# A change to a kernel

A Trainium2 kernel in raw Bass. Each change is traced through the code before it is run; then its result is given, and at the end why.

## The inputs

From the reference program:

~~~python
D_MODEL = 1024
BATCH = 1
SEQ = 256
DEPTH = 1
CHUNK = 64
Q_BLOCK = 128
SB_HEAD_DIM = 64
SB_HEADS = (D_MODEL // 2) // SB_HEAD_DIM
SB_WIDTH = SB_HEADS * SB_HEAD_DIM
GLA_HEADS = 4
GLA_DV = (D_MODEL // 2) // GLA_HEADS
GLA_DK = GLA_DV // 2
GLA_VWIDTH = GLA_HEADS * GLA_DV
GLA_KWIDTH = GLA_HEADS * GLA_DK
GLA_GATE_RANK = 16
GLA_TAU = 16.0
MIX_WIDTH = SB_WIDTH + GLA_VWIDTH
D_FF = 2816
CONV_WIDTH = 3
N_MOD = 6
EPS = 1e-6
IN_SPLITS = (SB_WIDTH, SB_WIDTH, SB_WIDTH,
             GLA_KWIDTH, GLA_KWIDTH, GLA_VWIDTH,
             GLA_VWIDTH, GLA_GATE_RANK)
IN_WIDTH = sum(IN_SPLITS)
DEPTH_2 = 2
N_A = DEPTH_2 // 2
N_B = DEPTH_2 - N_A
N_MEM = 256
HEAD_DIM = 64
RWKV_HEADS = 12
RWKV_DIM = RWKV_HEADS * HEAD_DIM
MEM_HEADS = 4
MEM_DIM = MEM_HEADS * HEAD_DIM
MIX_WIDTH_2 = RWKV_DIM + MEM_DIM
DECAY_LORA = 64
AAA_LORA = 64
MV_LORA = 32
GATE_LORA = 128
RWKV_IN = 3 * RWKV_DIM + DECAY_LORA + AAA_LORA + GATE_LORA
A_IN = RWKV_IN + MEM_DIM
MLA_HEADS = 12
def setup_inputs(seed=0):
    out = dict(first_inputs(seed))
    for name, value in second_inputs(seed + 1).items():
        if name != "x":
            out[name + "_2"] = value
    return out
def setup_inputs(seed=0):
    import zlib
    import numpy as np
    out = dict(_drawn_inputs(seed))
    spreads = {}
    factors = {'g_gla_out': 4.715,
     'g_norm2': 2.838,
     'b_conv': 5.502,
     'mem_norm_g_2': 8.0,
     'a_decay_up_2': 3.223,
     'a_lnx_g_2': 5.925,
     'a_lnx_b_2': 4.498,
     'a_norm2_g_2': 3.463,
     'kv_norm_g_2': 8.0,
     'kv_latent_g_2': 8.0,
     'b_norm1_g_2': 8.0,
     'b_q_norm_g_2': 8.0,
     'b_norm2_g_2': 4.748,
     'final_norm_g_2': 2.854}
    for name, (base, spread) in spreads.items():
        noise = np.random.default_rng([zlib.crc32(name.encode()), seed]).standard_normal(out[name].shape)
        drawn = base * np.exp(spread * noise) if base else spread * noise
        out[name] = __import__('jax').numpy.asarray(drawn.astype(out[name].dtype))
    for name, factor in factors.items():
        out[name] = (out[name] * factor).astype(out[name].dtype)
    return out
~~~

## The kernel

This version passes the check below. Parts that the changes do not touch are left out, as marked.

~~~python
import itertools
import math
from contextlib import ExitStack
import numpy as np
import concourse.bass as bass
from concourse import mybir
F = mybir.dt.float32
R = mybir.dt.float32r
I32 = mybir.dt.int32
ALU = mybir.AluOpType
ACT = mybir.ActivationFunctionType
AX = mybir.AxisListType.X
P = 128
T = 256
# ... lines 15 to 17 left out
NSPLIT = 3
# ... lines 19 to 50 left out
def constants():
# ... lines 52 to 72 left out
    half = 16
    inv = (np.float32(10000.0) ** (-np.arange(half, dtype=np.float32) / np.float32(half))).astype(np.float32)
# ... lines 75 to 112 left out
class Sig:
    def __init__(self, sem, step=1):
        self.sem, self.step, self.now, self.value, self.final = sem, step, 0, {}, False
    def tick(self, key):
        self.now += self.step
        assert self.value.setdefault(key, self.now) == self.now, key
        return self.sem, self.step
    def at(self, key):
        return self.sem, self.value[key] if self.final else self.value.get(key, 1)
# ... lines 122 to 131 left out
MUL, ADD, SUB, MAX, MIN = ALU.mult, ALU.add, ALU.subtract, ALU.max, ALU.min
def build(nc, A, outs):
    ctx = ExitStack()
    with ctx:
        sigs = []
        def sig(name, step=1):
            s = Sig(ctx.enter_context(nc.semaphore(name)), step)
            sigs.append(s)
            return s
        def sb(name, shape, dt=F, scope=ctx, side=None):
            return scope.enter_context(nc.sbuf_tensor(name, shape, dt, side=side))
        d_par, d_con0, d_con, d_x = (sig(f"landed_{n}", 16) for n in ("par", "con0", "con", "x"))
        d_mem, d_wfg = [sig(f"landed_mem{i}", 16) for i in range(4)], sig("landed_wfg", 16)
        d_mkv0 = [sig(f"landed_mkv0_{i}", 16) for i in range(4)]
        d_mkv = [sig(f"landed_mkv{i}", 16) for i in range(1, 4)]
        d_up, d_pos, d_out = (sig(f"landed_{n}", 16) for n in ("up", "pos", "out"))
        d_raw = [sig(f"landed_raw{i}", 16) for i in range(NRAW)]
        hi_made, lo_made = sig("w_hi_made"), sig("w_lo_made")
        chunk_done = sig("chunk_multiplied")
        mkv_done = sig("memory_chunk_multiplied")
        ada_done = sig("ada_chunk_scaled")
        evac_a, evac_v = sig("evacuated_by_act"), sig("evacuated_by_dve")
        h_hi_made, h_lo_made = sig("h_hi_made"), sig("h_lo_made")
        x_made = sig("x_made")
        sq_a, sq_v = sig("square_by_act"), sig("square_added_by_dve")
        rs_p, rs_a = sig("mean_by_pe"), sig("rs_by_act")
        ub_v = sig("scaled_by_dve")
        misc_pool, misc_a, misc_v = sig("const_by_pool"), sig("const_by_act"), sig("const_by_dve")
        ada_p = sig("ada_summed_by_pe")
        mod_v, mod_a = sig("mod_by_dve"), sig("mod_by_act")
        sb_p, sb_a, sb_v = sig("stick_by_pe"), sig("stick_by_act"), sig("stick_by_dve")
# ... lines 163 to 169 stand in the diff
        at_p, at_a, at_v = sig("att_by_pe"), sig("att_by_act"), sig("att_by_dve")
        b_p, b_a, b_v = sig("mla_by_pe"), sig("mla_by_act"), sig("mla_by_dve")
        rope_a, rope_v = sig("rope_by_act"), sig("rope_by_dve")
        vec = sb("vec", [P, NVEC])
        con = sb("con", [P, NCON])
        raw = [sb(f"raw{i}", [P, SLOT]) for i in range(NRAW)]
        sb("pad_low", [P, 32])
        split = []
        for i, n in enumerate((0, 0, 0, 32, 32, 0)):
            if n:
                sb(f"pad_w{i}", [P, n])
            split.append(sb(f"whi{i}" if i < NSPLIT else f"wlo{i - NSPLIT}", [P, SLOT], R))
        hi_s, lo_s = split[0:NSPLIT], split[NSPLIT:2 * NSPLIT]
        X = sb("X", [P, 8, T])
# ... lines 184 to 188 left out
        h_hi = sb("h_hi", [P, 8, T], R, hx, "right")
        h_lo = sb("h_lo", [P, 8, T], R, hx, "right")
        ub = sb("ub", [P, 8, T])
        rs_t = sb("rs_t", [P, T])
        ssb = sb("ssb", [P, 3, T])
        adac = sb("adac", [P, 2, 2, P])
        masks = sb("masks", [P, 7, P], R)
# ... lines 196 to 208 left out
        bank = [two_banks[i // 2][:, 512 * (i % 2):512 * (i % 2) + 512] for i in range(8)]
# ... lines 210 to 217 left out
        def v2(b, n=2):
            return b[:, :].rearrange("p (a t) -> p a t", a=n)
# ... lines 220 to 225 left out
        def sp_chunk(sp, n):
            name, i = order[n]
            w = CHUNKS[name][1]
            if n >= NRAW:
                m = n - NRAW
                if order[m][0] == "ada":
                    sp.wait_ge(*ada_done.at(order[m][1]))
                else:
                    sp.wait_ge(*lo_made.at(split_k[order[m]]))
            sp.dma_start(raw[n % NRAW][:, 0:w], A[name][i]).then_inc(*d_raw[n % NRAW].tick(n))
# ... lines 236 to 241 left out
        def act_split(act, k):
# ... lines 243 to 249 left out
            if order[n] in ROTARY:
                for to, of in TWICE:
                    x = act.activation(by_128(hi_s[k % NSPLIT])[:, :, to], by_96(raw[n % NRAW])[:, :, of], ACT.Copy)
# ... lines 253 to 255 left out
        def dve_split(dve, k):
# ... lines 257 to 262 left out
            if order[n] in ROTARY:
                for to, of in TWICE:
                    x = dve.tensor_tensor(by_128(lo_s[s])[:, :, to], by_96(raw[n % NRAW])[:, :, of],
# ... lines 266 to 270 left out
        def pe_chunk(pe, name, i, b, xhi, xlo, nk, m=P, per=2, tok_major=False, first=None,
                     by_tile=(), run=8, beside=None):
            k = split_k[name, i]
            hi, lo = hi_s[k % NSPLIT], lo_s[k % NSPLIT]
# ... lines 275 to 277 left out
            if by_tile:
                for o, (n, kt) in enumerate(by_tile):
                    a, x = (lo if n == 1 else hi), (xlo if n == 2 else xhi)
# ... lines 281 to 284 left out
                    for j in range(n_j):
                        sp = o == len(by_tile) - 1 and j == n_j - 1
                        i_ = pe.matmul(b[0:m, j * T:(j + 1) * T], a[:, kt * step + j * m:kt * step + j * m + m],
                                       x[:, kt, :], start=o == 0 and j == 0, stop=sp)
                        if sp:
# ... lines 290 to 293 left out
            for n, (a, x) in enumerate(((hi, xhi), (lo, xhi), (hi, xlo))):
# ... lines 295 to 311 left out
                for j in range(n_j):
                    for kt in range(nk):
                        if first is not None and j == 0 and n != 1:
                            first(pe, n, kt)
                        st = n == 0 and j == 0 and kt == 0
                        sp = n == 2 and j == n_j - 1 and kt == nk - 1
                        if tok_major:
                            i_ = pe.matmul(b[:, j * m:(j + 1) * m], x[:, kt, j * P:j * P + P],
                                           a[:, kt * step:kt * step + m], start=st, stop=sp)
# ... lines 321 to 329 left out
        def done_at(name, i):
            return chunk_done.at(split_k[name, i])
# ... lines 332 to 339 left out
        def dve_square(dve, tag, kt):
            if 1 <= kt <= 6:
# ... lines 342 to 344 left out
                dve.tensor_tensor(ssb[:, 0, :], ssb[:, 0, :], ssb[:, 1, :], ADD).then_inc(*sq_v.tick((tag, kt)))
        def x2_buffer(j):
            return ub[:, j, :]
        def act_square_x2(act, kt):
# ... lines 349 to 351 left out
            act.activation(x2_buffer(j), X[:, kt, :], ACT.Square, scale=V("g_final", kt)).then_inc(*sq_a.tick(("x2", kt)))
        def dve_square_x2(dve, kt):
            if 1 <= kt <= 6:
# ... lines 355 to 357 left out
                dve.tensor_tensor(x2_buffer(0), x2_buffer(0), x2_buffer(1), ADD).then_inc(*sq_v.tick(("x2", kt)))
# ... lines 359 to 382 left out
        def dve_scale(dve, tag, kt, src, gains, rs):
            dve.scalar_tensor_tensor(out=ub[:, kt, :], in0=src[:, kt, :], scalar=gains[:, kt:kt + 1], in1=rs,
                                     op0=MUL, op1=MUL).then_inc(*ub_v.tick((tag, kt)))
        def act_shift(act, tag, shift):
            for kt in range(8):
                act.wait_ge(*ub_v.at((tag, kt)))
# ... lines 389 to 457 left out
        def dve_ada(dve, i):
# ... lines 459 to 488 left out
            dve.tensor_tensor(z[0], z[0], z[1], ADD).then_inc(*ada_done.tick(i))
# ... lines 490 to 499 left out
        def dve_mod(dve, o, n, plus, key):
# ... lines 501 to 505 left out
            x.then_inc(*mod_v.tick(key))
# ... lines 507 to 518 left out
        def dve_square8(dve, tag):
            q = squares[tag]
            dve.wait_ge(*sq_a.at((tag, 1)))
            dve.tensor_tensor(q[:, 0:4, :], q[:, 0:4, :], q[:, 4:8, :], ADD).then_inc(*sq_v.tick((tag, 0)))
            dve.wait_ge(*sq_v.at((tag, 0)))
            dve.tensor_tensor(q[:, 0:2, :], q[:, 0:2, :], q[:, 2:4, :], ADD).then_inc(*sq_v.tick((tag, 1)))
# ... lines 525 to 536 left out
        def pe_mkv(pe, c):
            w, b = mkv_w[c], bank[c % 2]
            if c == 0:
                turns = [(j, 2 * part + kt) for part in range(4) for j in range(2) for kt in range(2)]
            else:
                pe.wait_ge(*d_mkv[c - 1].at(0))
                turns = itertools.product(range(2), range(8))
# ... lines 544 to 560 left out
        def act_evac1(act, c):
            name, i = ONE[c]
            b = bank[c % 2]
            if name == "w_in" and i >= 10:
                g = gg[:, 2 * (i - 10):2 * (i - 10) + 2, :]
                act.wait_ge(*done_one(c))
                act.activation(g, v2(b), ACT.Exp, scale=-1.0).then_inc(*evac_a.tick((name, i, "exp")))
# ... lines 568 to 570 left out
                act.activation(g, g, ACT.Exp, scale=-1.0).then_inc(*evac_a.tick((name, i, "sig")))
# ... lines 572 to 592 left out
            act.activation(to, v2(b), ACT.Copy, scale=scale).then_inc(*evac_a.tick((name, i)))
        def dve_evac1(dve, c):
# ... lines 595 to 599 left out
            if name[:3] == "mkv":
                dve.wait_ge(*rs_a.at("mem"))
                to = mkA if name == "mkv_a" else mkB
                dve.tensor_tensor(to[:, :, :], v2(b), bc(rs_m, 2, T), MUL).then_inc(*evac_v.tick((name, i)))
            elif name == "w_gf":
                dve.tensor_copy(gf, b[0:16, 0:T]).then_inc(*evac_v.tick((name, i)))
            elif i == 7:
                dve.tensor_copy(gk[:, :, :], v2(b)).then_inc(*evac_v.tick((name, i)))
            else:
                g = gg[:, 2 * (i - 10):2 * (i - 10) + 2, :]
                dve.wait_ge(*evac_a.at((name, i, "sig")))
                dve.tensor_tensor(g, v2(b), g, MUL).then_inc(*evac_v.tick((name, i)))
# ... lines 612 to 656 left out
        def dve_z(dve, p):
            s = p % NW
            dve.wait_ge(*sb_a.at(("ln", p)))
            dve.scalar_tensor_tensor(out=sW[s][:, :, :], in0=zpair(p), scalar=0.0, in1=sW[s][:, :, :], op0=MAX,
                                     op1=ADD).then_inc(*sb_v.tick(("max", p)))
# ... lines 662 to 694 left out
        def dve_gate(dve):
            dve.wait_ge(*gla_p.at("gate"))
            for j in range(2):
                dve.tensor_scalar(g1[:, j, :], GA[:, j * T:j * T + T], V("b_fg2", j), None,
                                  ADD).then_inc(*gla_v.tick(("bias", j)))
# ... lines 700 to 709 left out
        def dve_scan(dve):
# ... lines 711 to 715 left out
            dve.tensor_tensor_scan(g2f, rmask[:, 0:512], g1f, 0.0, MUL, ADD).then_inc(*gla_v.tick("cum"))
# ... lines 717 to 751 left out
        def dve_kv(dve, p):
# ... lines 753 to 755 left out
            for c in range(4):
                src = (GA, GB)[c % 2][:, (c // 2) * 256:(c // 2) * 256 + 256]
                if c == 0:
                    dve.tensor_copy(S1[:, p, 0, :], src).then_inc(*gla_v.tick(("S", p, 0)))
                else:
                    dve.wait_ge(*gla_v.at(("S", p, c - 1)))
                    dve.scalar_tensor_tensor(out=S1[:, p, c, :], in0=S1[:, p, c - 1, :],
                                             scalar=gdec[:, p * 4 + c:p * 4 + c + 1], in1=src, op0=MUL,
                                             op1=ADD).then_inc(*gla_v.tick(("S", p, c)))
# ... lines 765 to 775 left out
        def dve_go(dve, par):
            dve.wait_ge(*gla_a.at(("sq", par)))
            dve.tensor_copy(og[:, par:4:2, :], v2((GA, GB)[par])).then_inc(*gla_v.tick(("og", par)))
        gsq = [g2, g1]
        def act_gsq(act, par):
            act.wait_ge(*gla_p.at("o"))
            act.activation(gsq[par][:, :, :], v2((GA, GB)[par]), ACT.Square).then_inc(*gla_a.tick(("sq", par)))
# ... lines 783 to 787 left out
        def act_grs(act, par):
            g = gsq[par][:, :, :]
            act.wait_ge(*gla_p.at(("sq", par)))
            act.activation(g, v2((GA, GB)[par]), ACT.Ln, bias=C("eps"), scale=1.0 / 128).then_inc(*gla_a.tick(("ln", par)))
# ... lines 792 to 828 left out
        def act_one(act):
# ... lines 830 to 845 left out
            act.wait_ge(*ub_v.at(("n1", 4)))
# ... lines 847 to 893 left out
        def dve_one(dve):
# ... lines 895 to 903 left out
            for kt in range(0, 8, 4):
                dve.tensor_tensor(ub[:, kt:kt + 4, :], X[:, kt:kt + 4, :], bc(rs_t[:, :], 4, T),
                                  MUL).then_inc(*ub_v.tick(("n1", kt)))
# ... lines 907 to 918 left out
            for kt in range(8):
# ... lines 920 to 922 left out
                dve.tensor_scalar(ub[:, kt, :], ub[:, kt, :], mod[:, 8 + kt:9 + kt], mod[:, kt:kt + 1], MUL,
                                  ADD).then_inc(*ub_v.tick(("h1", kt)))
                dve.wait_ge(*ub_v.at(("h1", kt)))
# ... lines 926 to 1051 left out
        GATE1, GATE2 = mod[:, 16:24], mod[:, 40:48]
# ... lines 1053 to 1065 left out
        def act_residual(act, name, then=None):
            for i in range(4):
                if i == 0 and name == "w_out":
                    act.wait_ge(*ada_p.at(17))
                if i == 3 and then is not None:
                    act.wait_ge(*done_at(name, 3))
                    for kt in range(8):
                        act_gain1(act, then[0], kt, X, then[1], x_made.at((name, kt)))
                for f in (2 * i, 2 * i + 1):
                    act.wait_ge(*x_made.at((name, f)))
                    act_square(act, name, f, X[:, f, :])
                if i < 3 or then is not None:
                    act_split(act, split_k[name, i] + 3)
        def act_residual_a(act):
            def squares(*fs):
                for f in fs:
                    act.wait_ge(*x_made.at(("a_out", f)))
                    act_square(act, "a_out", f, X[:, f, :])
# ... lines 1084 to 1087 left out
            act.wait_ge(*done_at("a_out", 3))
            for kt in range(8):
                act_gain1(act, "nf2", kt, X, V("a_g2", 0, 8), x_made.at(("a_out", kt)))
            squares(4, 5, 6, 7)
            act_split(act, split_k["a_out", 3] + 3)
        def dve_residual_a(dve):
            def tiles(i):
                dve.wait_ge(*done_at("a_out", i))
                for j in range(2):
                    f = 2 * i + j
                    dve.tensor_tensor(X[:, f, :], res_bank("a_out", i)[:, j * T:j * T + T], X[:, f, :],
                                      ADD).then_inc(*x_made.tick(("a_out", f)))
# ... lines 1100 to 1108 left out
            for kt in range(8):
                dve_gain1(dve, "nf2", kt, X, V("a_g2", 0, 8))
# ... lines 1111 to 1113 left out
        def dve_residual(dve, name, then=None):
            for i in range(4):
                dve.wait_ge(*done_at(name, i))
                for j in range(2):
                    f = 2 * i + j
                    src = res_bank(name, i)[:, j * T:j * T + T]
                    if name == "w_out":
                        dve.scalar_tensor_tensor(out=X[:, f, :], in0=src, scalar=GATE1[:, f:f + 1], in1=X[:, f, :],
                                                 op0=MUL, op1=ADD).then_inc(*x_made.tick((name, f)))
                    else:
                        dve.tensor_tensor(X[:, f, :], src, X[:, f, :], ADD).then_inc(*x_made.tick((name, f)))
                if i == 3 and then is not None:
                    for kt in range(8):
                        dve_gain1(dve, then[0], kt, X, then[1])
# ... lines 1128 to 1131 left out
                if name == "w_out" and i == 3:
                    dve_split(dve, split_k[name, 2] + 3)
                    return
                if name != "w_out" or i != 2:
                    dve_split(dve, split_k[name, i] + 3)
                else:
                    dve.wait_ge(*ada_p.at(19))
                    dve_mod(dve, 32, 8, True, "scale2")
                    dve_mod(dve, 24, 8, False, "shift2")
                    dve.wait_ge(*mod_v.at("scale2"))
                    dve.tensor_tensor(mod[:, 32:40], mod[:, 32:40], V("g_norm2", 0, 8), MUL).then_inc(*mod_v.tick("gain2"))
                    dve.wait_ge(*mod_v.at("gain2"))
        wait_bank = {"w_out": lambda pe, i: (wait_evac1(pe, N1 - 4 + i) if i > 1 else pe.wait_ge(*sb_a.at(("w", 2))))}
# ... lines 1145 to 1152 stand in the diff
        DOWN = {"w_up": "w_down", "a_gu": "a_down", "b_gu": "b_down"}
        BEFORE = {"w_up": "w_out", "a_gu": "a_out", "b_gu": "b_out"}
        GAIN = {"a_gu": "a_g2", "b_gu": "b_g2"}
        def pe_ffn(pe, tag, up):
            before = BEFORE[up]
            if up == "w_up":
                pe_spin(pe, bank[5], 3)
                pe_mean(pe, before, bank[4])
                pe_spin(pe, bank[5], 4)
            for i in range(22):
                b = bank[i % 4]
                if i < 4:
                    r = RBANK.get(before, (0, 1, 2, 3)).index(i)
                    pe.wait_ge(*x_made.at((before, 2 * r + 1)))
                elif up == "w_up":
# ... lines 1168 to 1173 left out
                    pe_ada(pe, 19 + i // 4)
                if i == 0 and up != "w_up":
                    pe_mean(pe, before, bank[4])
            down = DOWN[up]
            for f in range(8):
                b = bank[4 + f % 4]
                if f >= 4:
                    pe.wait_ge(*x_made.at(("down" + tag, f - 4)))
                elif f == 0:
                    pe.wait_ge(*rs_a.at(before))
                elif f == 3 and up == "w_up":
                    pe.wait_ge(*mod_v.at("gate2"))
                for half in range(2):
# ... lines 1187 to 1207 stand in the diff
            before = BEFORE[up]
            if up == "w_up":
                act_rs(act, before, bank[4])
                act_shift(act, "n" + tag, mod[:, 24:32])
                act_split(act, split_k["w_out", 3] + 3)
            for i in range(24):
                if i < 22:
                    b, z = bank[i % 4], u[i % NU]
                    if up == "w_up":
                        act.wait_ge(*done_at(up, i))
                        if i >= NU:
                            act.wait_ge(*m_lo_v.at((tag, i - NU)))
                        for j in range(2):
# ... lines 1221 to 1233 left out
                if i >= 2:
# ... lines 1235 to 1237 left out
                    act.activation(m_hi[:, i - 2, :], u[(i - 2) % NU][:, 0, :], ACT.Copy).then_inc(*m_hi_a.tick((tag, i - 2)))
            down = DOWN[up]
            for f in range(8):
                for half in range(2):
                    act_split(act, split_k[down, 2 * f + half] + 3)
                if then is not None:
                    if f == 0:
                        act.wait_ge(*done_at(up, 21))
                        if tag == "f1":
                            act.wait_ge(*misc_v.at("g12"))
                    act_gain1(act, then[0], f, X, then[1], x_made.at(("down" + tag, f)))
                act.wait_ge(*x_made.at(("down" + tag, f)))
                act_square(act, "down" + tag, f, X[:, f, :])
                if tag == "f1":
                    act_square_x2(act, f)
        def dve_ffn(dve, tag, up, then=None):
            before = BEFORE[up]
            if up == "w_up":
                dve.wait_ge(*rs_a.at(before))
                for kt in range(8):
                    dve_scale(dve, "n" + tag, kt, X, mod[:, 32:40], rs_t[:, :])
                dve_shift(dve, "n" + tag, mod[:, 24:32])
                dve_split(dve, split_k["w_out", 3] + 3)
            for i in range(24):
                if i < 22:
                    b, z = bank[i % 4], u[i % NU]
                    if up == "w_up":
                        for j in (1, 0):
                            f = i + 22 * j
                            dve.wait_ge(*up_a.at((tag, "tap2", i, j)))
                            dve.scalar_tensor_tensor(out=z[:, j, 1:T], in0=b[:, j * T:j * T + T - 1],
                                                     scalar=V("w_conv1", f), in1=z[:, j, 1:T], op0=MUL,
                                                     op1=ADD).then_inc(*up_v.tick((tag, "tap1", i, j)))
                        for j in (1, 0):
                            f = i + 22 * j
                            dve.wait_ge(*up_v.at((tag, "tap1", i, j)))
                            x = dve.scalar_tensor_tensor(out=z[:, j, 2:T], in0=b[:, j * T:j * T + T - 2],
                                                         scalar=V("w_conv0", f), in1=z[:, j, 2:T], op0=MUL, op1=ADD)
                        x.then_inc(*up_v.tick((tag, "tap0", i)))
                    else:
                        dve.wait_ge(*done_at(up, i))
                        if i == 0:
                            dve.wait_ge(*rs_a.at(before))
                        dve.tensor_tensor(z[:, 1, :], b[:, 0:T], rs_t[:, :], MUL).then_inc(*up_v.tick((tag, "rs", i)))
# ... lines 1282 to 1286 left out
                        dve.tensor_tensor(g12[:, :], V("g_final", 0, 8), V("a_g1", 0, 8), MUL).then_inc(*misc_v.tick("g12"))
                        dve_mod(dve, 40, 8, True, "gate2")
                        dve.wait_ge(*mod_v.at("gate2"))
                        dve.wait_ge(*misc_v.at("g12"))
                if 1 <= i < 23:
                    z, b = u[(i - 1) % NU], bank[(i - 1) % 4]
                    dve.wait_ge(*up_a.at((tag, "silu", i - 1)))
                    other = z[:, 0, :] if up == "w_up" else b[:, T:2 * T]
                    dve.tensor_tensor(z[:, 0, :], other, z[:, 1, :], MUL).then_inc(*up_v.tick((tag, "mul", i - 1)))
                if i >= 2:
                    dve.wait_ge(*m_hi_a.at((tag, i - 2)))
                    dve.tensor_tensor(m_lo[:, i - 2, :], u[(i - 2) % NU][:, 0, :], m_hi[:, i - 2, :].bitcast(F),
                                      SUB).then_inc(*m_lo_v.tick((tag, i - 2)))
            down = DOWN[up]
# ... lines 1301 to 1312 stand in the diff
                if then is not None and f == 7:
                    dve_gain1(dve, then[0], f, X, then[1])
                dve_split(dve, split_k[down, 2 * f + 1] + 3)
                if then is not None and f < 7:
                    dve_gain1(dve, then[0], f, X, then[1])
                dve_square(dve, "down" + tag, f)
                if tag == "f1":
                    dve_square_x2(dve, f)
        class Head:
            def __init__(self, key, S, cp, st, rows):
                self.key, self.S, self.cp, self.rows, self.n = key, S, cp, rows, rows[1].stop
                self.mx, self.sums, self.inv = st[:, 0:2], st[:, 2:4], st[:, 4:6]
        ALL_KEYS, CAUSAL = (slice(0, 256), slice(256, 512)), (slice(0, 128), slice(128, 384))
        def qk_mem(q, mk, h):
            r0 = 64 * (h % 2)
            return q[r0:r0 + 64, h // 2, :], mk[r0:r0 + 64, h // 2, :]
        def pe_scores_mem(pe, hd, q, k):
            a, b = hd.rows
            pe.matmul(hd.S[:, a], q[:, 0:P], k, start=True, stop=False)
            pe.matmul(hd.S[:, b], q[:, P:T], k, start=False, stop=True).then_inc(*at_p.tick((hd.key, "s")))
        def dve_maxima(dve, hd):
            dve.wait_ge(*at_p.at((hd.key, "s")))
            for j, w in enumerate(hd.rows):
                x = dve.reduce_max(hd.mx[:, j:j + 1], hd.S[:, w], AX, negate=True)
            x.then_inc(*at_v.tick((hd.key, "max")))
        def act_weights(act, hd, before=None):
            act.wait_ge(*at_v.at((hd.key, "max")))
            if before is not None:
                act.wait_ge(*at_p.at((before.key, "o")))
# ... lines 1342 to 1344 left out
            x.then_inc(*at_a.tick((hd.key, "p")))
        def dve_normed(dve, hd):
            dve.wait_ge(*at_a.at((hd.key, "p")))
            dve.reciprocal(hd.inv, hd.sums).then_inc(*at_v.tick((hd.key, "inv")))
            dve.wait_ge(*at_v.at((hd.key, "inv")))
            for j, w in enumerate(hd.rows):
                x = dve.tensor_scalar(hd.cp[:, w], hd.cp[:, w], hd.inv[:, j:j + 1], None, MUL)
            x.then_inc(*at_v.tick((hd.key, "norm")))
        def pe_turn_q(pe, hd):
            pe.wait_ge(*at_v.at((hd.key, "norm")))
# ... lines 1355 to 1362 left out
            x.then_inc(*at_p.tick((hd.key, "t")))
        def act_turned(act, hd):
            act.wait_ge(*at_p.at((hd.key, "t")))
            act.activation(hd.cp[:, 0:hd.n], hd.S[:, 0:hd.n], ACT.Copy).then_inc(*at_a.tick((hd.key, "t")))
        def pe_weighted(pe, hd, o, v):
            rest = o if hd.rows is ALL_KEYS else o[:, P:T]
            pe.matmul(o, v[:, 0, :], hd.cp[:, 0:T], start=True, stop=False)
            pe.matmul(rest, v[:, 1, :], hd.cp[:, T:hd.n], start=False, stop=True).then_inc(*at_p.tick((hd.key, "o")))
# ... lines 1371 to 1429 left out
        def sp_up(sp):
            sp.wait_ge(*x_made.at(("downf1", 7)))
            sp.dma_start(upda[:, :], A["up_da"]).then_inc(*d_up.tick("da"))
            sp.dma_start(upg[:, :], A["up_g"]).then_inc(*d_up.tick("g"))
# ... lines 1434 to 1437 left out
        def dve_ain(dve, n):
            i = A_IN[n]
            b = ABANK[n]
            dve.wait_ge(*done_at("a_in", n))
            if i == 10:
                dve.scalar_tensor_tensor(out=qm[:, :, :], in0=v2(b), scalar=0.125, in1=bc(rs_t[:, :], 2, T), op0=MUL,
# ... lines 1444 to 1447 left out
            dve.tensor_tensor(ssb[:, 0:2, :], v2(b), bc(rs_t[:, :], 2, T), MUL).then_inc(*in_v.tick(("z", n)))
# ... lines 1449 to 1456 left out
        def act_lora(act):
# ... lines 1458 to 1460 left out
            act.activation(lo2[:, 1, :], lo2[:, 1, :], ACT.Sigmoid).then_inc(*in_a.tick("sig"))
        def dve_shift_token(dve, n):
# ... lines 1463 to 1465 left out
            for j in range(2):
# ... lines 1467 to 1469 left out
                dve.scalar_tensor_tensor(out=o[:, 1:T], in0=ssb[:, j, 0:T - 1], scalar=V("mu", f), in1=o[:, 1:T],
                                         op0=MUL, op1=ADD).then_inc(*in_v.tick(("p", i, j)))
# ... lines 1472 to 1481 left out
        def pe_front(pe, q, s):
            at, rt, b, k, v, t, sg, cu = front_of(q)
            if s == "up":
                pe.wait_ge(*in_a.at("sig"))
# ... lines 1486 to 1507 left out
        def act_front(act, q, s):
# ... lines 1509 to 1548 left out
            if s == "norm":
                act.wait_ge(*fr_p.at((q, "sq")))
                act.activation(t, v2(FA), ACT.Ln, bias=C("tiny")).then_inc(*fr_a.tick((q, "ln")))
# ... lines 1552 to 1625 left out
        def pe_back(pe, q, s):
# ... lines 1627 to 1630 left out
            X, E, XV, Re = blocks(at), blocks(k), blocks(b), k
# ... lines 1632 to 1774 left out
        def act_back(act, q, s):
# ... lines 1776 to 1798 left out
            if s == "N1":
                act.wait_ge(*bk_p.at((q, s)))
                act.activation(b, v2(A[:, 0:512]), ACT.Ln, bias=C("lnx_eps"), scale=1.0 / 64).then_inc(*bk_a.tick((q, "ln")))
                act.wait_ge(*bk_a.at((q, "ln")))
                act.activation(b, b, ACT.Exp, scale=-0.5).then_inc(*bk_a.tick((q, s)))
        def dve_back(dve, q, s):
# ... lines 1805 to 1807 left out
            X = blocks(at)
# ... lines 1809 to 1815 left out
            if s == "D":
                dve.wait_ge(*bk_v.at((q, "lv1")))
                dve.tensor_tensor(D, D, bc(C("id64"), 8, CH), ADD).then_inc(*bk_v.tick((q, s)))
# ... lines 1819 to 1825 left out
            if s[0] == "a":
                dve.wait_ge(*bk_p.at((q, s)))
                dve.tensor_tensor(eight(X), halves_of(A), mask8(LEVELS[int(s[1])]), MUL).then_inc(*bk_v.tick((q, s)))
            if s[0] == "b":
                dve.wait_ge(*bk_p.at((q, s)))
                dve.tensor_tensor(in_turn(D), halves_of(B), in_turn(D), ADD).then_inc(*bk_v.tick((q, s)))
# ... lines 1832 to 1834 left out
            if s == "X3":
                dve.wait_ge(*bk_p.at((q, s)))
                dve.tensor_tensor(by_parity(k), halves_of(A), by_parity(rt), ADD).then_inc(*bk_v.tick((q, s)))
            if s == "X4":
# ... lines 1839 to 1845 left out
                dve.tensor_tensor(QT.rearrange("p (c j) f -> p c j f", j=2),
                                  two[:, :, 256:384].rearrange("p c (j f) -> p c j f", f=CH),
                                  C("id64").rearrange("p (c j f) -> p c j f", c=1, j=1).to_broadcast([P, 2, 2, CH]),
                                  ADD).then_inc(*bk_v.tick((q, s)))
# ... lines 1850 to 1857 left out
            if s == "N0":
                dve.wait_ge(*bk_p.at((q, s)))
                dve.scalar_tensor_tensor(out=rt, in0=v2(B[:, 0:512]), scalar=-1.0 / 64, in1=rt, op0=MUL,
                                         op1=ADD).then_inc(*bk_v.tick((q, s)))
            if s == "N1":
# ... lines 1863 to 1866 left out
                for j in range(2):
                    n = 2 * q + j
                    dve.scalar_tensor_tensor(out=rt[:, j, :], in0=rt[:, j, :], scalar=V("lnx_g", n), in1=t[:, j, :],
                                             op0=MUL, op1=ADD).then_inc(*bk_v.tick((q, "bonus", j)))
                dve.wait_ge(*bk_v.at((q, "bonus", 1)))
                dve.wait_ge(*bk_p.at((q, "gate")))
                dve.tensor_tensor(rt, rt, v2(B[:, 512:1024]), MUL).then_inc(*bk_v.tick((q, "N2")))
        def pe_mem(pe, h, phase):
            hd = headsA[h]
            if phase == "scores":
                if h < 2:
                    pe.wait_ge(*in_v.at(("z", 0)))
                else:
                    pe.wait_ge(*at_a.at((headsA[h - 2].key, "t")))
# ... lines 1881 to 1883 left out
            else:
                pe.wait_ge(*at_a.at((hd.key, "t")))
# ... lines 1886 to 1893 left out
        def act_mem_pair(act, z):
            act.wait_ge(*at_p.at((headsA[2 * z + 1].key, "o")))
# ... lines 1896 to 2185 left out
        def dve_a(dve):
# ... lines 2187 to 2194 left out
            def root():
                dve.wait_ge(*rs_a.at("x2"))
                dve.tensor_tensor(rs_t[:, :], rs1, rs2, MUL).then_inc(*in_v.tick("rs"))
# ... lines 2198 to 2219 left out
            dve.tensor_scalar(oma[:, :], V("k_a", 0, 6), -1.0, 1.0, MUL, ADD).then_inc(*misc_v.tick("oma"))
# ... lines 2221 to 2363 left out
        turns = sb("turns", [P, T], F, sc)
# ... lines 2365 to 2380 left out
        def sp_pos(sp):
            sp.wait_ge(*x_made.at(("downf2", 7)))
            sp.dma_start(posi[:, :], A["pos"].partition_broadcast(P)).then_inc(*d_pos.tick(0))
# ... lines 2384 to 2386 left out
        def pe_scores(pe, s):
            hd = headsB[s]
            if s >= 3:
                pe.wait_ge(*at_a.at((headsB[s - 3].key, "t")))
# ... lines 2391 to 2401 left out
            pe.matmul(hd.S[:, 0:384], M_ID, M_IL, start=False, stop=True).then_inc(*at_p.tick((hd.key, "s")))
        def pe_values(pe, s):
            hd = headsB[s]
            pe.wait_ge(*at_a.at((hd.key, "t")))
# ... lines 2406 to 2412 left out
        def act_mix_b(act, n):
            f = tile_b(n)
            act.wait_ge(*at_p.at((("B", 2 * n + 1), "o")))
            act.wait_ge(*done_at("kv_down", 1))
# ... lines 2417 to 2422 left out
        def dve_angle(dve):
# ... lines 2424 to 2428 left out
            dve.tensor_scalar(turns[:, :], posf[:, :], C("per"), C("turn"), MUL, ADD).then_inc(*rope_v.tick("turns"))
            dve.wait_ge(*rope_v.at("turns"))
            dve.tensor_scalar(turns[:, :], turns[:, :], MAGIC, None, ADD).then_inc(*rope_v.tick("up"))
            dve.wait_ge(*rope_v.at("up"))
            dve.tensor_scalar(turns[:, :], turns[:, :], MAGIC, None, SUB).then_inc(*rope_v.tick("whole"))
        def dve_reduced(dve):
            dve.wait_ge(*rope_v.at("whole"))
            for n, part in enumerate((PI_A, PI_B, PI_C)):
                dve.scalar_tensor_tensor(out=posf[:, :], in0=turns[:, :], scalar=-part, in1=posf[:, :], op0=MUL,
                                         op1=ADD).then_inc(*rope_v.tick(("less", n)))
                dve.wait_ge(*rope_v.at(("less", n)))
            dve.tensor_scalar(posf[:, :], posf[:, :], C("phase"), None, ADD).then_inc(*rope_v.tick("phase"))
# ... lines 2441 to 2446 left out
        def dve_table(dve):
            dve.wait_ge(*rope_a.at("sin"))
            dve.tensor_scalar(qtab[ROPE, :], ktab[ROPE, :], QK_SCALE, None, MUL)
            dve.tensor_scalar(qtab[0:64, :], ktab[0:64, :], 0.0, QK_SCALE, MUL, ADD).then_inc(*rope_v.tick("table"))
# ... lines 2451 to 2478 left out
        def dve_scaled(dve, tag):
            n, o, _ = LAT[tag]
            dve.wait_ge(*rs_a.at(tag))
            for j in range(n):
                dve.scalar_tensor_tensor(out=ub[:, o + j, :], in0=ct[:, j, :],
                                         scalar=V("lat_g" if tag == "lat" else "qn_g", j), in1=rs_l[:, :], op0=MUL,
                                         op1=MUL).then_inc(*ub_v.tick((tag, j)))
        def act_part(act, tag):
            n, o, _ = LAT[tag]
            for j in range(n):
                act.wait_ge(*ub_v.at((tag, j)))
                act.activation(c_hi[:, o + j, :], ub[:, o + j, :], ACT.Copy).then_inc(*b_a.tick((tag, "hi", j)))
        def dve_part(dve, tag):
            n, o, _ = LAT[tag]
            for j in range(n):
                dve.wait_ge(*b_a.at((tag, "hi", j)))
                dve.tensor_tensor(c_lo[:, o + j, :], ub[:, o + j, :], c_hi[:, o + j, :].bitcast(F),
                                  SUB).then_inc(*b_v.tick((tag, "lo", j)))
        def wait_c(tag):
            def first(pe, n, kt):
                if n == 0:
                    pe.wait_ge(*b_a.at((tag, "hi", kt)))
                else:
                    pe.wait_ge(*b_v.at((tag, "lo", kt)))
            return first
        def act_bevac(act, c):
            name, i = BCH[c]
            b = BBANK[c]
            act.wait_ge(*done_at(name, i))
# ... lines 2508 to 2512 left out
        def dve_bevac(dve, c):
            name, i = BCH[c]
            b = BBANK[c]
            dve.wait_ge(*done_at(name, i))
            if c < 5:
                dve.wait_ge(*rs_a.at("downf2"))
            if c == 0:
                dve.tensor_tensor(ct[:, 0:2, :], v2(b), bc(rs_t[:, :], 2, T), MUL).then_inc(*b_v.tick(("evac", c)))
            elif c == 1:
                dve.tensor_tensor(kr[ROPE, :], b[ROPE, 0:T], rs_t[ROPE, :], MUL).then_inc(*b_v.tick(("evac", c)))
# ... lines 2523 to 2528 left out
            elif name == "b_in":
                dve.tensor_tensor(ct[:, 2 * i - 2:2 * i, :], v2(b), bc(rs_t[:, :], 2, T), MUL).then_inc(*b_v.tick(("evac", c)))
            else:
                dve.wait_ge(*rope_v.at("table"))
                dve.tensor_tensor(qc[:, 2 * i:2 * i + 2, :], v2(b), bc(qtab[:, :], 2, T), MUL).then_inc(*b_v.tick(("evac", c)))
# ... lines 2534 to 2653 left out
        def act_b(act):
            def gain():
                act.wait_ge(*done_at("a_down", 15))
# ... lines 2657 to 2876 left out
        def sp_mkv(sp, c):
            name, i = ONE[c]
            sp.dma_start(mkv_w[c], A[name][i]).then_inc(*d_mkv[c - 1].tick(0))
        def sp_program(sp):
            sp.dma_start(vec[:, :], A["vecs"]).then_inc(*d_par.tick(0))
            for n in range(len(order)):
                if n == 0:
                    for h in range(4):
                        t2, c2 = slice(2 * h, 2 * h + 2), slice(512 * h, 512 * h + 512)
                        sp.dma_start(mem[:, t2, :], A["memT"][:, t2, :]).then_inc(*d_mem[h].tick(0))
                        sp.dma_start(mkv_w[0][:, c2], A["mkv_a"][0][:, c2]).then_inc(*d_mkv0[h].tick(0))
                if n == 2:
                    sp.dma_start(con[:, 0:NFIRST], A["cons"][:, 0:NFIRST]).then_inc(*d_con0.tick(0))
                    sp_mkv(sp, 1)
                    sp.dma_start(X[:, :, :], A["xT"]).then_inc(*d_x.tick(0))
# ... lines 2892 to 2895 left out
                if order[n] == WHEN_CON:
                    sp.dma_start(con[:, NFIRST:NCON], A["cons"][:, NFIRST:NCON]).then_inc(*d_con.tick(0))
                    sp.dma_start(wfg[:, :], A["w_fg2"]).then_inc(*d_wfg.tick(0))
# ... lines 2899 to 2903 left out
            for j in range(4):
                sp.wait_ge(*x_made.at(("out", 2 * j + 1)))
                sp.dma_start(outs[:, 2 * j:2 * j + 2, :], X[:, 2 * j:2 * j + 2, :]).then_inc(*d_out.tick(j))
            sp.wait_ge(*d_out.at(3))
# ... lines 2908 to 3031 left out
~~~

## The check

Each version is built for the chip and then run in the instruction-level simulator with its race detector on. The run must end, and the outputs must be finite and agree with the reference within bounds. A version can fail by a data race, a semaphore race, a deadlock, NaN or inf, wrong values, a read of memory that it has not written, or a refusal by the build. The simulator fills memory that was never written with NaN and refuses most reads of bytes that still belong to an earlier tile.

## Change 1, to the kernel above

~~~diff
--- before.py
+++ after.py
@@ -163,7 +163,7 @@
         gla_p, gla_a, gla_v = sig("gla_by_pe"), sig("gla_by_act"), sig("gla_by_dve")
         mem_a = sig("mem_by_act")
         up_a, up_v, m_hi_a, m_lo_v = sig("up_by_act"), sig("up_by_dve"), sig("m_hi_made"), sig("m_lo_made")
-        down_p = sig("down_by_pe")
+        down_p = sig("down_low_part_multiplied")
         in_a, in_v = sig("rwkv_in_by_act"), sig("rwkv_in_by_dve")
         fr_p, fr_a, fr_v = sig("front_by_pe"), sig("front_by_act"), sig("front_by_dve")
         bk_p, bk_a, bk_v = sig("back_by_pe"), sig("back_by_act"), sig("back_by_dve")
@@ -1145,8 +1145,8 @@
         mix_of = {"w_out": (mm_hi, mm_lo)}
         sc.close()
         s2 = ExitStack()
-        m_hi = sb("m_hi", [P, 22, T], R, s2)
-        m_lo = sb("m_lo", [P, 22, T], R, s2)
+        gated = sb("gated", [P, 2, 22, T], R, s2)
+        m_hi, m_lo = gated[:, 0, :, :], gated[:, 1, :, :]
         NU = 4
         u = [sb(f"u{i}", [P, 2, T], F, s2) for i in range(NU)]
         s2.close()
@@ -1187,21 +1187,26 @@
                     k = split_k[down, 2 * f + half]
                     hi, lo = hi_s[k % NSPLIT], lo_s[k % NSPLIT]
                     pe.wait_ge(*hi_made.at(k))
-                    if f == 0 and half == 1:
-                        turns = [(n, kt) for kt in range(11) for n in range(3)]
+                    if f == 0:
+                        turns = [(n, kt) for kt in range(11) for n in range(2)]
                     else:
-                        turns = [(n, kt) for n in range(3) for kt in range(11)]
+                        turns = [(n, kt) for n in range(2) for kt in range(11)]
                     for o, (n, kt) in enumerate(turns):
-                        a, x = (lo if n == 1 else hi), (m_lo if n == 2 else m_hi)
+                        g = 11 * half + kt
                         if n == 1:
                             pe.wait_ge(*lo_made.at(k))
                         if f == 0 and n == 0:
-                            pe.wait_ge(*m_hi_a.at((tag, 11 * half + kt)))
-                        if f == 0 and n == 2:
-                            pe.wait_ge(*m_lo_v.at((tag, 11 * half + kt)))
+                            pe.wait_ge(*m_hi_a.at((tag, g)))
+                            pe.wait_ge(*m_lo_v.at((tag, g)))
                         last = o == len(turns) - 1
-                        x_ = pe.matmul(b[:, 0:T], a[:, kt * P:kt * P + P], x[:, 11 * half + kt, :],
-                                       start=half == 0 and o == 0, stop=half == 1 and last)
+                        if n == 0:
+                            x_ = pe.matmul(v2(b), hi[:, kt * P:kt * P + P], gated[:, :, g, :],
+                                           start=half == 0 and o == 0, stop=False)
+                            if f == 7 and half == 1 and kt == 10:
+                                x_.then_inc(*down_p.tick(tag))
+                        else:
+                            x_ = pe.matmul(b[:, 0:T], lo[:, kt * P:kt * P + P], m_hi[:, g, :],
+                                           start=False, stop=half == 1 and last)
                         if last:
                             x_.then_inc(*chunk_done.tick(k))
         def act_ffn(act, tag, up, then=None):
@@ -1301,12 +1306,26 @@
             for f in range(8):
                 b = bank[4 + f % 4]
                 dve_split(dve, split_k[down, 2 * f] + 3)
-                dve.wait_ge(*done_at(down, 2 * f + 1))
                 key = ("down" + tag, f)
+                if f == 7:
+                    dve.wait_ge(*down_p.at(tag))
+                else:
+                    dve.wait_ge(*done_at(down, 2 * f + 1))
                 if up == "w_up":
+                    dve.scalar_tensor_tensor(out=X[:, f, :], in0=b[:, T:2 * T], scalar=GATE2[:, f:f + 1], in1=X[:, f, :],
+                                             op0=MUL, op1=ADD).then_inc(*ub_v.tick(key))
+                    dve.wait_ge(*ub_v.at(key))
+                    if f == 7:
+                        dve.wait_ge(*done_at(down, 15))
                     dve.scalar_tensor_tensor(out=X[:, f, :], in0=b[:, 0:T], scalar=GATE2[:, f:f + 1], in1=X[:, f, :],
                                              op0=MUL, op1=ADD).then_inc(*x_made.tick(key))
                 else:
+                    dve.tensor_tensor(ub[:, f, :], b[:, T:2 * T], rs_t[:, :], MUL).then_inc(*ub_v.tick((key, "low")))
+                    dve.wait_ge(*ub_v.at((key, "low")))
+                    dve.tensor_tensor(X[:, f, :], ub[:, f, :], X[:, f, :], ADD).then_inc(*ub_v.tick((key, "added")))
+                    dve.wait_ge(*ub_v.at((key, "added")))
+                    if f == 7:
+                        dve.wait_ge(*done_at(down, 15))
                     dve.tensor_tensor(ub[:, f, :], b[:, 0:T], rs_t[:, :], MUL).then_inc(*ub_v.tick(key))
                     dve.wait_ge(*ub_v.at(key))
                     dve.tensor_tensor(X[:, f, :], ub[:, f, :], X[:, f, :], ADD).then_inc(*x_made.tick(key))
~~~

### Trace

1. The hunks, in order.
- Hunk 1 renames the semaphore behind `down_p`.
- Hunk 2 replaces `m_hi` and `m_lo` by one float32r tensor `gated` [P, 2, 22, T], with the two names as views.
- Hunk 3 (`pe_ffn`, down loop) goes from three passes to two. The `n == 0` matmul streams `gated[:, :, g, :]` into `v2(b)`, the whole bank `bank[4 + f % 4]`. The `n == 1` matmul writes `b[:, 0:T]`. A new `down_p.tick(tag)` is added, and the `m_lo_v` wait moves to `n == 0`.
- Hunk 4 (`dve_ffn`, down loop) adds a read of `b[:, T:2 * T]` before the read of `b[:, 0:T]`, adds `ub_v` ticks, and for f = 7 waits on `down_p` first and on `done_at(down, 15)` later.

2. Space and first writes. `gated` holds 2 × 22 × 256 × 4 = 45056 bytes per partition, the same as two tensors of 22528 bytes. `m_hi[:, i - 2, :]` is written by the activation in `act_ffn` and `m_lo[:, i - 2, :]` by the subtraction in `dve_ffn`, for i = 2 to 23, so tiles 0 to 21 are all written under the new name. `m_lo` begins at byte 22528, a multiple of 4. The footprint is unchanged.

3. Is the wide matmul legal? The moving operand `gated[:, :, g, :]` is [128, 2, 256] with an outer step of 22 × 256 = 5632 elements, inside one row and below the 32768 that overflows the step field. The output `v2(b)` is 512 fp32 columns. The Trainium skill's page "PSUM — Partial Sum Buffer" allows one matmul 512 fp32 columns, which is one bank. The operand fits exactly.

4. Accumulation. For f = 1, half = 0, the first turn is (0, 0) with `start=True`; it clears the bits of bank 5 and writes all 512 columns. Later `n == 0` turns add hi·m_hi into columns 0:256 and hi·m_lo into columns 256:512. The `n == 1` turns add lo·m_hi into columns 0:256. For f = 0 the order is (0,0), (1,0), (0,1), and so on, and the first turn again carries the start. DVE adds both halves into X, scaled by `GATE2` or `rs_t`, so the three products of the old code are all present. The sum is the same up to rounding order.

5. Operand waits on PE. For f = 0 each `n == 0` turn waits on `m_hi_a.at((tag, g))` and `m_lo_v.at((tag, g))`, with g from 0 to 10 and then 11 to 21. The `n == 1` turn for the same g follows and reads only `m_hi[:, g, :]`, after `lo_made.at(k)`. Could the interleaved f = 0, half = 0 order block? It needs `lo_made` of the first down chunk, which is issued three chunks ahead in the up loop by lines that are left out. The new `m_lo_v` waits for g ≤ 10 are met within DVE's up loop. No cycle appears in the printed lines.

6. The upper halves of banks 4 to 7 are now written. Who held them before? f = 0 waits on `rs_a.at(before)` for bank 4, f = 3 on `mod_v.at("gate2")` for bank 7 when `up == "w_up"`, and f ≥ 4 on `x_made.at(("down" + tag, f - 4))`. That tick sits on DVE's last instruction for the tile, issued after waits on the instructions that read the upper half. So at f = 4 both reads of bank 4 from f = 0 are complete. Other users of these upper halves lie in lines that are left out.

7. DVE for f = 0 to 6. It waits on `done_at(down, 2 * f + 1)`, ticked on the last matmul of half 1. Matmuls complete in program order, as the Trainium skill's page "TensorE: Matmul & The Clock Gate" states, so the bank is quiet. Each same-engine read after write is fenced: `ub_v.at(key)` in the `w_up` branch, and `(key, "low")`, `(key, "added")`, `key` in the other. The second write of `ub[:, f, :]` follows the `"added"` wait, which covers the read of the first value. These trips are ordered.

8. Semaphores. `down_p` gets one tick per tag, at f = 7, half = 1, n = 0, kt = 10, which is turn o = 10 of 22, so `last` is false and that matmul carries a single increment. All ticks come from PE. The new `ub_v` keys are distinct and all come from DVE; `Sig` numbers them in issue order. In the `w_up` branch the key `("down" + tag, f)` differs from the `"n" + tag` keys of `dve_scale`. Whether `down_p` had another use in the omitted lines cannot be seen.

9. The last trip, f = 7, `b = bank[7]`. PE order in half 1: turns (0,0) to (0,10) write columns 0:512, and (0,10) increments `down_p`. Then turns (1,0) to (1,10), eleven matmuls, write `b[:, 0:T]` on 128 partitions, and only (1,10) ticks `chunk_done`. DVE runs `dve.wait_ge(*down_p.at(tag))` and at once reads `in0=b[:, T:2 * T]`.

10. Does anything order that read against the eleven matmuls? After it: no PE wait lies between turn (0,10) and turn (1,10) except `pe.wait_ge(*lo_made.at(k))`, with k the split of chunk 15. DVE made that split three chunks earlier, through `dve_split(dve, split_k[down, 12] + 3)` at f = 6, so the wait is met before the read and does not involve it. Before it: `dve.wait_ge(*done_at(down, 15))` stands after the upper read in both branches and guards only the read of `b[:, 0:T]`. The read and the matmuls are therefore unordered.

11. Do disjoint columns save it? The bytes differ: columns 256:512 are final after turn (0,10), and PE writes only 0:256. But both ranges lie in the same 2 KiB bank, `two_banks[3][:, 512:1024]`, on all four quadrants. The PSUM page of the Trainium skill states that a TensorE write and a VectorE read in one bank and quadrant collide even at disjoint columns, and that guards must go by bank and not by address. The passing code keeps to this, for instance `dve_go` waits for ACT's read of `GA` before its own. The overlap is a bank conflict, first met in the first feed-forward block, `up == "w_up"`, and repeated in the two later ones.

12. Remaining places. `dve_split(dve, split_k[down, 15] + 3)` and `dve_gain1` still follow the second wait, so the readers of X and the slot reuse keep their order. `act_ffn` waits on `x_made`, which still marks the final value of each tile. The removed wait `done_at(down, 15)` is only postponed, not lost.

13. Weighing. Shapes, space and arithmetic close, and no deadlock shows in the printed lines. The one open fault is the f = 7 read of the upper half of bank 7 while PE still accumulates into its lower half, with no semaphore between them on any schedule. The values themselves would be right in a byte-exact model, so a pass depends on the detector ignoring the shared bank. The forecast is a data race, as a PSUM bank conflict on bank 7 at the end of the first down projection.

Verdict before the run: it fails with a data race (chance of passing: 10 in 100).

### Result

The version failed with a data race.

~~~text
PsumBankConflict: PSUM bank conflict (core 0): DVE READ(banks3) and the earlier PE WRITE(banks3) both use PSUM bank 7, partitions 0-31, and nothing orders them: the earlier instruction is PE instruction #2464 and engine DVE is only synchronized with PE instructions through #2453.
Prior Instruction I-7716 :  PE Matmult wait:S[w_lo_made]>=55 out=[dt.float32@banks3_set+512:[[1024, 128], [1, 256]]] in=[dt.float32r@gated_set+5376:[[11264, 128], [1, 256]], dt.float32r@wlo0_set+1280:[[2048, 128], [1, 128]]] start_tensor_calc=False stop_tensor_calc=True tile_size=(128, 128) tile_position=(0, 0)  update:S[chunk_multiplied]++1
Current Instruction I-3299 : DVE TensorScalarPtr wait:S[down_low_part_multiplied]>=1 out=[dt.float32@X_set+1792:[[2048, 128], [1, 256]]] in=[dt.float32@banks3_set+768:[[1024, 128], [1, 256]], dt.float32@mod_set+47:[[48, 128], [1, 1]], dt.float32@X_set+1792:[[2048, 128], [1, 256]]] op0=AluOpType.mult reverse0=False op1=AluOpType.add reverse1=False apply_transpose=False is_tensor_scalar_addr=False is_scalar_tensor_tensor=True is_tensor_tensor_scan=False negate_second_output=False  update:S[scaled_by_dve]++1
~~~

## Trying a fix

Steps 9 to 11 found this fault. DVE I-3299 reads bank 7 after `down_low_part_multiplied` reaches 1, synchronized through PE #2453, and nothing orders it after PE #2464, which writes that bank. The repair must make f = 7 wait for `done_at(down, 15)` before its first read, in both branches.

~~~diff
--- before.py
+++ after.py
@@ -1203,6 +1203,4 @@
                             x_ = pe.matmul(v2(b), hi[:, kt * P:kt * P + P], gated[:, :, g, :],
                                            start=half == 0 and o == 0, stop=False)
-                            if f == 7 and half == 1 and kt == 10:
-                                x_.then_inc(*down_p.tick(tag))
                         else:
                             x_ = pe.matmul(b[:, 0:T], lo[:, kt * P:kt * P + P], m_hi[:, g, :],
@@ -1308,14 +1306,9 @@
                 dve_split(dve, split_k[down, 2 * f] + 3)
                 key = ("down" + tag, f)
-                if f == 7:
-                    dve.wait_ge(*down_p.at(tag))
-                else:
-                    dve.wait_ge(*done_at(down, 2 * f + 1))
+                dve.wait_ge(*done_at(down, 2 * f + 1))
                 if up == "w_up":
                     dve.scalar_tensor_tensor(out=X[:, f, :], in0=b[:, T:2 * T], scalar=GATE2[:, f:f + 1], in1=X[:, f, :],
                                              op0=MUL, op1=ADD).then_inc(*ub_v.tick(key))
                     dve.wait_ge(*ub_v.at(key))
-                    if f == 7:
-                        dve.wait_ge(*done_at(down, 15))
                     dve.scalar_tensor_tensor(out=X[:, f, :], in0=b[:, 0:T], scalar=GATE2[:, f:f + 1], in1=X[:, f, :],
                                              op0=MUL, op1=ADD).then_inc(*x_made.tick(key))
@@ -1325,6 +1318,4 @@
                     dve.tensor_tensor(X[:, f, :], ub[:, f, :], X[:, f, :], ADD).then_inc(*ub_v.tick((key, "added")))
                     dve.wait_ge(*ub_v.at((key, "added")))
-                    if f == 7:
-                        dve.wait_ge(*done_at(down, 15))
                     dve.tensor_tensor(ub[:, f, :], b[:, 0:T], rs_t[:, :], MUL).then_inc(*ub_v.tick(key))
                     dve.wait_ge(*ub_v.at(key))
~~~

With one wait on the last matmul of each tile, both DVE reads follow every PE write to the bank, for f = 7 as for f = 0 to 6, which raised no message. The wide matmuls and two passes stay. No new wait can block, since PE does not need the f = 7 result to finish chunk 15. The remaining risk is a hidden fault in the later blocks, in left-out users of banks 4 to 7 or `ub`. Chance of passing: 88 in 100.

The patched version passed the check.

The run confirms that one wait on `done_at(down, 2 * f + 1)` clears the conflict in all blocks; the patched version was not run on a chip. The patch cures the fault and keeps the two passes and the wide matmul. It gives up the early read of the upper half at f = 7 beside the last eleven matmuls. `down_p` stays declared, with no tick or wait in the printed lines. No hunk was tested alone.

## Why change 1 failed

The deciding rule comes from the message and from the Trainium skill's page "PSUM — Partial Sum Buffer": two engines in one bank and quadrant must be ordered, even at disjoint columns. That page records a collision error and wrong read data on trn2, so a chip would be harmed whenever the two overlap in time (not run). Before the change, `dve.wait_ge(*done_at(down, 2 * f + 1))` stood before any read of `b`, for every f.

The trace in hindsight. Steps 9 to 11 decided it, and they hold: step 9 counted the matmuls after the `down_p` tick, step 10 found no ordering, and step 11 applied the bank rule.

The message settles step 13's doubt: the detector checks by bank. Steps 5, 6 and 8 rested on left-out lines, and step 11's slice of `two_banks[3]` on an unprinted allocation, which the offset in the message bears out. The patched version keeps the interleaved f = 0 order and the upper-half writes for every f, and its pass settles steps 5 and 6 in the simulator only. It drops the `down_p` tick and wait, so step 8's question about other uses of that semaphore stays unanswered.

To carry over. When a change lets DVE or ACT access part of a PSUM bank on a semaphore ticked in the middle of a matmul group, list the matmuls issued after that tick and check whether any writes the same bank and quadrant with no wait that orders it after the access; disjoint columns do not make the access safe.
